# A change to a kernel

A Trainium2 kernel in raw Bass. Each change is traced through the code before it is run; then its result is given, and at the end why.

## The inputs

From the reference program:

~~~python
D_MODEL = 1024
BATCH = 1
SEQ = 256
DEPTH = 2
GRID_W = 64
CTX_LEN = 256
MIX_WIDTH = D_MODEL
RWKV_WIDTH = MIX_WIDTH // 2
CONV_WIDTH = MIX_WIDTH - RWKV_WIDTH
HEAD_SIZE = 64
RWKV_HEADS = RWKV_WIDTH // HEAD_SIZE
DECAY_LORA = 64
ICLR_LORA = 64
GATE_LORA = 128
CONV_K = 3
D_FF = 7 * D_MODEL // 2
N_EXPERTS = 8
TOP_K = 2
N_DENSE = (DEPTH + 1) // 2
N_MOE = DEPTH // 2
DN_ALPHA = (2 * DEPTH) ** 0.25
DN_BETA = (8 * DEPTH) ** -0.25
LN_EPS = 1e-5
GN_EPS = 64e-5
NORM_EPS = 1e-12
PROJ_SIZES = (RWKV_WIDTH, RWKV_WIDTH, RWKV_WIDTH, 2 * DECAY_LORA, 2 * ICLR_LORA, GATE_LORA, CONV_WIDTH, CONV_WIDTH, CONV_WIDTH)
PROJ_COLS = sum(PROJ_SIZES)
SPLIT_IDX = tuple(sum(PROJ_SIZES[:i + 1]) for i in range(len(PROJ_SIZES) - 1))
VALUE_GROUPS = (2, 8)
kernel_name = "hybrid_rwkv7_shortconv_moe_deepnorm_dit"
~~~

The reference program's inputs, by name, type and shape:

~~~text
x: float32 [1, 256, 1024]
c: float32 [1, 1024]
ctx: float32 [1, 256, 1024]
c_ctx: float32 [1024]
w_mod: float32 [2, 1024, 6144]
b_mod: float32 [2, 6144]
w_in: float32 [2, 1024, 3456]
rk_w0: float32 [2, 2, 512]
rk_w2: float32 [2, 2, 64, 512]
rk_a0: float32 [2, 2, 512]
rk_a2: float32 [2, 2, 64, 512]
rk_kk: float32 [2, 512]
rk_ka: float32 [2, 512]
rk_rk: float32 [2, 8, 64]
rk_g2: float32 [2, 128, 512]
rk_lnx_g: float32 [2, 512]
rk_lnx_b: float32 [2, 512]
conv_w: float32 [2, 3, 512]
w_out: float32 [2, 1024, 1024]
ln1_g: float32 [2, 1024]
ln1_b: float32 [2, 1024]
ln2_g: float32 [2, 1024]
ln2_b: float32 [2, 1024]
ffn_w1: float32 [1, 1024, 3584]
ffn_w3: float32 [1, 1024, 3584]
ffn_w2: float32 [1, 3584, 1024]
router_w: float32 [1, 1024, 8]
router_b: float32 [1, 8]
moe_w1: float32 [1, 8, 1024, 3584]
moe_w3: float32 [1, 8, 1024, 3584]
moe_w2: float32 [1, 8, 3584, 1024]
~~~

## The kernel

This version passes the check below. Parts that the changes do not touch are left out, as marked.

~~~python
import concourse.bass as bass
from concourse import mybir
from contextlib import ExitStack
def hybrid_kernel(nc, x, c, ctx, c_ctx, w_mod, b_mod, w_in, rk_w0, rk_w2, rk_a0, rk_a2, rk_kk, rk_ka, rk_rk, rk_g2,
                  rk_lnx_g, rk_lnx_b, conv_w, w_out, ln1_g, ln1_b, ln2_g, ln2_b, ffn_w1, ffn_w3, ffn_w2,
                  router_w, router_b, moe_w1, moe_w3, moe_w2, out):
    fp32 = mybir.dt.float32
    i32 = mybir.dt.int32
    f32r = mybir.dt.float32r
    ALU = mybir.AluOpType
    ACT = mybir.ActivationFunctionType
    AX = mybir.AxisListType
    P = 128
    L = w_mod.shape[0]
    D = x.shape[2]
    KD = D // P
    TC, TL = ctx.shape[1], x.shape[1]
    T = TC + TL
    W = rk_kk.shape[1]
    NP = W // P
    HS = 64
    NH = W // HS
# ... lines 23 to 25 left out
    NE = moe_w1.shape[1]
    DECAY = 0.6065306597126334
    ALPHA = float((2 * L) ** 0.25)
    LN_EPS, GN_EPS = 1e-5, 64e-5
# ... lines 30 to 37 left out
    with es:
        def sb(name, shape, dt=fp32):
            return es.enter_context(nc.sbuf_tensor(name, shape, dt))
        sems = {}
        def sem(name):
            if name not in sems:
                sems[name] = es.enter_context(nc.semaphore(name))
            return sems[name]
        def wait(eng, name, value):
            if isinstance(value, int) and value <= 0:
                return
            eng.wait_ge(sem(name), value)
        x_store = nc.dram_tensor("x_store", [P, KD, T], fp32).ap()
        n_slots = (NE + TL * 2 // SLOTS) * SLOTS
# ... lines 52 to 57 stand in the diff
        above = sb("above", [P, P])
        ident_c = sb("ident_c", [P, HS])
        level_c = sb("level_c", [P, 2, 6, HS])
        par = sb("par", [P, L, P])
        ccol = sb("ccol", [P, 2 * KD])
        csig = sb("csig", [P, 2 * KD])
        cs = sb("cs", [P, 2 * KD + 30])
        mc = sb("mc", [P, L, 2, 6 * KD])
        one_ka = sb("one_ka", [P, L, NP])
        qm = sb("qm", [P, 2 * NP * NT])
        qt = sb("qt", [P, 2 * NP * NT])
        e1 = sb("e1", [P, 2, NP, NT])
        e2 = sb("e2", [P, 2, NP, NT])
        fac = sb("fac", [P, 2, NP, 4])
        COLS = {}
        at = 0
        for nm, n in (("b_mod", 6 * KD), ("w0", 2 * NP), ("a0", 2 * NP), ("kk", NP), ("ka", NP), ("rk", NP),
                      ("lnxg", NP), ("lnxb", NP), ("conv", 3 * NP), ("ln1g", KD), ("ln1b", KD), ("ln2g", KD),
# ... lines 76 to 79 left out
        def pcol(l, nm, i=0):
            return par[:, l, COLS[nm] + i:COLS[nm] + i + 1]
# ... lines 82 to 87 left out
        arena = sb("arena", [P, SIZE])
# ... lines 89 to 92 left out
        def area(off, *dims):
            n = 1
            for d in dims:
                n *= d
            assert off + n <= SIZE, (off, n)
            v = arena[:, off:off + n]
            if len(dims) == 1:
                return v
            names = "abcdef"[:len(dims)]
            return v.rearrange(f"p ({' '.join(names)}) -> p {' '.join(names)}", **dict(zip(names, dims)))
        same = area(o_rest + 8192, 8, P)
        level = area(o_rest + 8192 + 8 * P, 6, P)
        tri = area(o_rest + 8192 + 14 * P, 4, P)
        X = area(o_x, KD, T)
# ... lines 107 to 109 left out
        MIX = area(o_mix, KD, T)
        xrows = area(o_mix, NT, D)
        w2z = area(o_mix, 2, 2, W)
        g2 = area(o_mix, W)
# ... lines 114 to 116 left out
        VTK = area(o_hb, NT, NP, P)
        RATE1 = area(o_hb + 2048, NP, T)
        V = area(o + 4096, NP, T)
# ... lines 120 to 123 left out
        Y = area(o + 16384, NP, T)
        CC = area(o + 18432, NP, T)
        U = area(o + 20480, NP, T)
        GD = area(o + 22528, T)
# ... lines 128 to 135 left out
        MC = area(o_stage + 3584, NP, HS)
        AR = [area(o + 23040, NP, 2, P), area(o + 24064, NP, 2, P), area(o_stage + 2560, NP, 2, P)]
        mt = area(o_mix + 1536, NP, HS)
        wk = []
        for q in range(2):
            b = o_ring + q * 6144
            wk.append({
                "S1": [area(b, 4, HS), area(b + 256, 4, HS)], "S2": [area(b + 512, 4, 2, HS), area(b + 1024, 4, 2, HS)],
                "BK": [area(b + 1536, 4, P), area(b + 2048, 4, P)], "LC": area(b + 2560, 4, HS),
                "LM": area(b + 2816, 6, 4, HS), "T": [area(b + 4352, 4, HS), area(b + 4608, 4, HS)],
                "XT": area(b + 4864, 2, 2 * P), "TF": area(b + 5376, 2, P), "ZI": area(b + 5632, 2, P),
# ... lines 147 to 153 stand in the diff
        RTB = area(o + 12288, NP, T)
        RSQ = area(o + 14336, NP, T)
        RRS = area(o + 2048, NP, T)
        FS = area(o + 16384, 2, T)
        FP = area(o + 17408, 2, T)
        FACC = area(o + 18432, KD, T)
        HT = area(o_ln, 2, T)
# ... lines 161 to 166 left out
        ps = es.enter_context(nc.psum_tensor("bank", [P, 8, 512], fp32))
        bank = [ps[:, i, :] for i in range(8)]
# ... lines 169 to 269 left out
        def halves(d):
            return (slice(0, HS), slice(HS, P)) if d == 0 else (slice(HS, P), slice(0, HS))
        def half(i):
            return slice(HS * i, HS * i + HS)
        def blk(i):
            return slice(32 * i, 32 * i + 32)
# ... lines 276 to 288 left out
                    un += st_ % 4 != 3 or i_ < 2
                    updates[l_, st_, i_] = un
        UTOT = [updates[l_, 7, 3] for l_ in range(L)]
        def CTOK(l, ct):
            both = l < L - 1 or NP <= ct < 3 * NP + 2
# ... lines 294 to 299 stand in the diff
        NC = len(CHUNKS)
        rw = sb("rw", [P, KD, NE])
        rb = sb("rb", [P, NE])
        o_m = o_ring + 14 * UNIT
        table_at = [o_m + 5888]
# ... lines 305 to 338 left out
        assert o_ring + MRING * MUNIT <= o_m and table_at[0] <= o_ln, (table_at, o_ln)
# ... lines 340 to 356 left out
        def spans(b, s):
            n = CHUNKS[s][1]
            if n == 1024:
                return [(ps[:, b:b + 2, :].rearrange("p b n -> p (b n)")[:, 0:768], slice(0, 768))]
            return [(bank[b][:, 0:n // 2], slice(0, n // 2)), (bank[b + 1][:, 0:n // 4], slice(n // 2, n // 2 + n // 4))]
        def turned(b, s):
            n = CHUNKS[s][1] // 512 * 3
            return ps[:, b:b + 2, :].rearrange("p b (f n) -> p (b f) n", n=P)[:, 0:n], n
# ... lines 365 to 398 left out
        def results(eng, i, wide, narrow):
# ... lines 400 to 403 left out
            for q in narrow:
                eng.dma_start(y[NS_A:SLOTS, 256 * q:256 * q + 256], YS[blk(q), 512:768]).then_inc(sem("m_yo"), 16)
# ... lines 406 to 418 left out
        def moe_act(act, ln_act):
# ... lines 420 to 435 left out
            def item(i, more):
# ... lines 437 to 451 left out
                act.activation(YS, ps[:, 6:8, :].rearrange("p b n -> p (b n)")[:, 0:768], ACT.Copy).then_inc(sem("m_ys"), 1)
# ... lines 453 to 472 left out
        def moe_dve(dve, ln_dve, modulate, link):
# ... lines 474 to 491 left out
            tt(chosen, one_hot[:, 0], one_hot[:, 1], ALU.add).then_inc(sem("chosen"), 1)
# ... lines 493 to 495 left out
            ps = pk(3, 3, NE)
# ... lines 497 to 548 left out
            for m in range(KD):
                dve.wait_ge(sem("m_sc"), m // 2 + 1)
                stt(out=X[:, m, TC:T], in0=pk(m // 2, 2, TL)[:, m % 2], scalar=mc[:, 1, 1, 5 * KD + m:5 * KD + m + 1],
                    in1=X[:, m, TC:T], op0=ALU.mult, op1=ALU.add).then_inc(sem("z"), 1)
            ln_dve(3, slice(TC, T))
        def moe_pe(pe, ln_pe):
            mm = nc.tensor.matmul
# ... lines 556 to 570 left out
            ps = pk(3, 3, NE)
# ... lines 572 to 575 left out
            mm(ps[:, 2], ones_t, chosen[:, 1], start=False, stop=True).then_inc(sem("rank_mm"), 1)
# ... lines 577 to 661 left out
            ln_pe(3, slice(TC, T))
            for t in range(2):
                for h in range(2):
                    n = 2 * t + h
                    for k in range(4):
                        if t == 0:
                            pe.wait_ge(sem("ln_x"), 3 * KD + 4 * h + k + 1)
                        ins = nc.tensor.transpose(bank[n][:, k * P:(k + 1) * P], X[:, 4 * h + k, TC + P * t:TC + P * (t + 1)],
# ... lines 670 to 689 left out
        def _(pool):
            pc = [0]
            def link(ins):
                pc[0] += 1
                ins.then_inc(sem("pool_chain"), 1)
                pool.wait_ge(sem("pool_chain"), pc[0])
            def blocks(b):
                n, w = P >> b, 1 << b
                v = same[:, b, :].rearrange("p (n w) -> p n w", w=w)
                link(nc.gpsimd.memset(same[:, b, :], 1.0))
# ... lines 700 to 704 left out
            link(nc.gpsimd.tensor_copy(keep[:, 0], same[:, 0, :]))
            nc.gpsimd.memset(cs[:], 0.0).then_inc(sem("consts"), 1)
            link(nc.gpsimd.memset(mean_w[:], 1.0 / D))
            link(nc.gpsimd.memset(same[:, 7, :], 1.0))
            for b in range(1, 7):
                blocks(b)
            for b in range(6):
                link(nc.gpsimd.tensor_tensor(level[:, b, :], same[:, b + 1, :], same[:, b, :], ALU.subtract))
            for i in range(2):
                link(nc.gpsimd.tensor_copy(ident_c[half(i), :], keep[half(i), 0, half(i)]))
            for i, b in ((1, 6), (2, 7)):
                link(nc.gpsimd.tensor_copy(keep[:, i], same[:, b, :]))
            for i, (base, cm, st) in enumerate(((-1, -1, 1), (-1, 1, -1), (0, -1, 1), (0, 1, -1))):
                v = tri[:, i, :]
                link(nc.gpsimd.memset(v, 1.0))
                ins = nc.gpsimd.affine_select(out=v, in_=v, compare_op=ALU.is_ge, fill=0.0, base=base,
# ... lines 721 to 726 stand in the diff
                for i in range(2):
                    link(nc.gpsimd.tensor_tensor(level_c[half(i), d], level[half(i), :, half(i)],
                                                 tri[half(i), d:d + 1, half(i)].to_broadcast([HS, 6, HS]), ALU.mult))
            pool.sem_inc(sem("consts"), 1)
            for l in range(L):
# ... lines 732 to 736 left out
                nc.gpsimd.tensor_tensor(Qflat, Qflat, qm[:].unsqueeze(2).to_broadcast([P, 2 * NP * NT, P + 1]),
# ... lines 738 to 743 left out
                for st in range(8):
                    d, cn = st // 4, 8 * l + st
                    for k in range(6):
                        for q in range(2):
                            w, n = wk[q], 2 * cn + q + 1
                            if k == 0:
                                pool.wait_ge(sem("act_lc"), n)
                                wait(pool, "dve_t0", n - 2)
                                nc.gpsimd.tensor_tensor(w["LM"][:, 0], w["LC"],
                                                        level_c[:, d, 0, None].to_broadcast([P, 4, HS]), ALU.mult) \
# ... lines 754 to 756 left out
                            nc.gpsimd.tensor_tensor(w["LM"][:, k], w["LC"],
                                                    level_c[:, d, k, None].to_broadcast([P, 4, HS]), ALU.mult) \
# ... lines 759 to 761 left out
                rtok = LTOK(l)
                pool.wait_ge(sem("bonus_in"), NP * (l + 1))
                for i, k in enumerate(list(range(NP, KD)) + list(range(NP))):
# ... lines 765 to 767 left out
                    nc.gpsimd.tensor_tensor(HL[k][:, rtok], MIX[:, k, rtok], HH[k][:, rtok], ALU.subtract) \
# ... lines 769 to 774 left out
            pool.wait_ge(sem("mix"), NP * L)
# ... lines 776 to 778 left out
        def _(act):
            def load_params(l):
                if l:
                    wait(act, "par_T", l)
                srcs = [(b_mod[l], "b_mod"), (rk_w0[l], "w0"), (rk_a0[l], "a0"), (rk_kk[l], "kk"), (rk_ka[l], "ka"),
                        (rk_rk[l], "rk"), (rk_lnx_g[l], "lnxg"), (rk_lnx_b[l], "lnxb"), (conv_w[l], "conv"),
# ... lines 785 to 801 left out
            for k in range(KD):
                act.wait_ge(sem("xT"), k + 1)
                act.activation(X[:, k, :], bank[k % 4][:], ACT.Copy).then_inc(sem("xT_act"), 1)
# ... lines 805 to 807 left out
                act.activation(mrow[:], bank[mod_bank[m]][:], ACT.Copy).then_inc(sem("mod_rows"), 1)
            def ln_act(n, tok, l, g, b):
                for k in range(KD):
                    act.wait_ge(sem("ln_d"), KD * n + k + 1)
                    if k >= 2 or n:
# ... lines 813 to 819 stand in the diff
                       .then_inc(sem("ln_x"), 1)
            def hi_parts(n):
                for k in range(KD):
                    act.wait_ge(sem("h_ready"), KD * n + k + 1)
                    act.activation(HH[k][:, :], HT[:, k % 2], ACT.Copy).then_inc(sem("h_hi"), 1)
            mod_rows(0)
            for l in range(L):
                dst = [R[:, i] for i in range(NP)] + [K[:, i] for i in range(NP)] + [V[:, i] for i in range(NP)] + \
                      [WD, AD, GD] + [CB[:, i] for i in range(NP)] + [CC[:, i] for i in range(NP)]
# ... lines 829 to 833 left out
                for ct in range(NCT):
                    if 0 <= ct - 16 < 2 * NP:
# ... lines 836 to 838 left out
                        act.activation(mrow[:], bank[6][:], ACT.Sigmoid, bias=pcol(l, "w0", i)).then_inc(sem("lora_sig"), 1)
                    if ct < len(dst):
                        act.wait_ge(sem("proj_mm"), NCT * l + ct + 1)
                        f = {3 * NP: ACT.Tanh, 3 * NP + 2: ACT.Sigmoid}.get(ct, ACT.Copy)
                        tok = CTOK(l, ct)
                        act.activation(dst[ct][:, tok], bank[ct % 4][:, tok], f).then_inc(sem("proj_act"), 1)
# ... lines 845 to 848 left out
                    if ct == 2:
                        act.wait_ge(sem("xa"), 2 * l + 1)
                        act.dma_start(x_store, X).then_inc(sem("x_out"), 16)
# ... lines 852 to 857 left out
                    if ct == NCT - 2:
                        act.wait_ge(sem("q_in"), l + 1)
                        act.activation(e1[:].rearrange("p d j t -> p (d j t)"), qm[:], ACT.Exp, scale=-DECAY)
                        act.activation(e2[:].rearrange("p d j t -> p (d j t)"), qt[:], ACT.Exp, scale=-DECAY) \
# ... lines 862 to 867 left out
                    if (ct - 12) % 3 == 0 and 0 <= (ct - 12) // 3 < NP:
                        j = (ct - 12) // 3
                        act.wait_ge(sem("kk_ss"), NP * l + j + 1)
                        act.activation(tmp_k(j), tmp_k(j), ACT.Sqrt).then_inc(sem("kk_norm"), 1)
                if l == 0:
                    mod_rows(2)
                for i in range(2 * NP):
# ... lines 875 to 878 left out
                    act.activation(tmp[:, j % 2] if d == 0 else RATE1[:, j], bank[4 + i % 3][:], ACT.Sigmoid,
                                   bias=pcol(l, "a0", d * NP + j)).then_inc(sem("lora_sig"), 1)
                act.wait_ge(sem("prep_done"), l + 1)
                act.dma_start(g2, rk_g2[l]).then_inc(sem("g2_load"), 16)
                def stage(cn, st):
# ... lines 884 to 889 left out
                    act.activation(EX[:, 2], Q[:, d, :, tj, excl], ACT.Exp, scale=s).then_inc(sem("ex"), 1)
                def corner(st, q):
# ... lines 892 to 896 left out
                    act.activation(lc, sc[:, :, :, 0:HS], ACT.Copy).then_inc(sem("act_lc"), 1)
# ... lines 898 to 901 left out
                def product(st, k):
                    cn = 8 * l + st
                    for q in range(2):
                        act.wait_ge(sem("pe_x"), (5 * cn + k - 1) * 2 + q + 1)
                        act.activation(wk[q]["XT"], ps[:, 4 * q:4 * q + 2, 0:2 * P], ACT.Copy).then_inc(sem("act_xs"), 1)
                def z_in(st, z, q):
                    act.wait_ge(sem("pe_zi"), 4 * (8 * l + st) + 2 * z + q + 1)
                    act.activation(wk[q]["ZI"], ps[:, 4 * q + 2:4 * q + 4, 2 * P:3 * P], ACT.Copy).then_inc(sem("act_zi"), 1)
                def z_out(st, z, q):
                    i = z if st < 4 else 1 - z
                    act.wait_ge(sem("pe_z"), 4 * (8 * l + st) + 2 * z + q + 1)
                    act.activation(wk[q]["ZS"][half(i)].rearrange("s h p n -> s h (p n)"),
                                   ps[half(i), 4 * q + 2:4 * q + 4, 3 * P:4 * P], ACT.Copy).then_inc(sem("act_z"), 1)
                def turned_last(st, q):
                    act.wait_ge(sem("pe_tt"), 2 * (8 * l + st) + q + 1)
                    act.activation(wk[q]["TF"], ps[:, 4 * q:4 * q + 2, P:2 * P], ACT.Copy).then_inc(sem("act_t5"), 1)
# ... lines 918 to 928 left out
                for st in range(8):
# ... lines 930 to 940 left out
                    elif st == 6:
                        act.wait_ge(sem("x_out"), 16 * (l + 1))
                        act.wait_ge(sem("ex"), 8 * (l + 1))
                        act.dma_start(X, x_store).then_inc(sem("x_in"), 16)
                    if st == 7:
                        act.wait_ge(sem("conv"), NP * (l + 1))
                        for k in range(NP, KD):
                            act.activation(HH[k][:, LTOK(l)], MIX[:, k, LTOK(l)], ACT.Copy).then_inc(sem("mix_hi"), 1)
# ... lines 949 to 963 left out
                    z_in(st, 0, 1)
                for z in range(2):
                    for q in range(2 if z else 0):
                        z_in(7, 1, q)
# ... lines 968 to 985 stand in the diff
                s0 = split_of[("out", l, 0)]
                for u in range(1, KD // 2):
                    split_hi(act, s0 + u)
                if l == 0:
# ... lines 990 to 993 left out
                if l == 0:
                    act.wait_ge(sem("slot_0"), 1)
                    for rows in (slot_x, slot_y):
                        act.dma_start(rows.rearrange("(i s) d -> s i d", s=SLOTS),
                                      area(o_mix, 1, D)[0:SLOTS].to_broadcast([SLOTS, n_slots // SLOTS, D])) \
# ... lines 999 to 1018 left out
                    ln_act(1, slice(0, T), 0, "ln2g", "ln2b")
            moe_act(act, ln_act)
        @block.vector
        def _(dve):
            ch = [0]
            def link(ins):
                ch[0] += 1
                ins.then_inc(sem("dve_chain"), 1)
                dve.wait_ge(sem("dve_chain"), ch[0])
# ... lines 1028 to 1033 left out
            def params(l):
                dve.wait_ge(sem("par_T"), l + 1)
                link(nc.vector.tensor_copy(par[:, l, :], bank[4][:, 0:P]))
                nc.vector.tensor_scalar(one_ka[:, l, :], par[:, l, COLS["ka"]:COLS["ka"] + NP], -1.0, 1.0,
                                        ALU.mult, ALU.add).then_inc(sem("par"), 1)
# ... lines 1039 to 1041 left out
            def mod_cols(m):
# ... lines 1043 to 1045 left out
                for i in range(4):
                    c0 = 16 * part + 8 * (i // 2) + i % 2
                    src = bank[b][:, i * P:(i + 1) * P].rearrange("p (q s) -> p q s", s=32)[:, :, 0:2]
                    bias = par[:, l, c0:c0 + 7:2].unsqueeze(2).to_broadcast([P, 4, 2])
                    dst = mc[:, l, :, c0:c0 + 7:2].rearrange("p s q -> p q s")
                    ins = nc.vector.tensor_tensor(dst, src, bias, ALU.add)
# ... lines 1052 to 1055 left out
                else:
                    c1 = KD if part == 0 else 4 * KD
                    nc.vector.tensor_scalar(mc[:, l, :, c1:c1 + KD], mc[:, l, :, c1:c1 + KD], 1.0, None, ALU.add) \
# ... lines 1059 to 1062 left out
            def modulate(l, n, shift, scale, streams, first, cut_):
                for k in range(KD):
# ... lines 1065 to 1067 left out
                    for s in streams:
                        tok = slice(TC, T) if s else slice(0, TC)
                        wait(dve, first[0], first[1] + k + 1)
                        ins = nc.vector.tensor_scalar(dst[:, tok], X[:, k, tok],
                                                      mc[:, l, s, scale * KD + k:scale * KD + k + 1],
                                                      mc[:, l, s, shift * KD + k:shift * KD + k + 1], ALU.mult, ALU.add)
# ... lines 1074 to 1079 left out
                tok = slice(TC if streams == (1,) else 0, T)
                nc.vector.tensor_scalar(X[:, :, tok], X[:, :, tok], ALPHA, None, ALU.mult).then_inc(sem("xa"), 1)
            def ln_dve(n, tok):
                dve.wait_ge(sem("ln_mean"), n + 1)
                for k in range(KD):
# ... lines 1085 to 1096 stand in the diff
                dve.wait_ge(sem("mod_cols"), 3 * l + 1)
                modulate(l, 2 * l, 0, 1, (0, 1), ("xT_act", 0) if l == 0 else ("ln_x", KD * (2 * l - 1)), True)
                s0 = split_of[("in", l, 0)]
                def conv(j):
                    stt = nc.vector.scalar_tensor_tensor
                    m, ctok = MIX[:, NP + j], LTOK(l)
                    dve.wait_ge(sem("proj_u"), NP * l + j + 1)
                    link(nc.vector.tensor_scalar(m[:, ctok], U[:, j, ctok], pcol(l, "conv", NP + j), None, ALU.mult))
# ... lines 1105 to 1108 left out
                    for tap, dst, src in ((0, 1, 0), (2, 0, 1)):
                        for mr, ur, n in rows:
                            link(stt(out=mr[:, :, dst:n - 1 + dst], in0=ur[:, :, src:n - 1 + src],
                                     scalar=pcol(l, "conv", tap * NP + j), in1=mr[:, :, dst:n - 1 + dst],
                                     op0=ALU.mult, op1=ALU.add))
                    nc.vector.tensor_tensor(m[:, ctok], m[:, ctok], CB[:, j, ctok], ALU.mult).then_inc(sem("conv"), 1)
                for ct in range(NCT):
# ... lines 1116 to 1118 left out
                    if j >= 0:
                        dve.wait_ge(sem("proj_mm"), NCT * l + ct + 1)
                        dve.wait_ge(sem("proj_act"), (5 * NP + 3) * l + 4 * NP + 3 + j + 1)
                        tok = CTOK(l, ct)
                        nc.vector.tensor_tensor(U[:, j, tok], CC[:, j, tok], bank[ct % 4][:, tok], ALU.mult) \
# ... lines 1124 to 1126 left out
                    if 0 <= ct - 16 < 2 * NP:
# ... lines 1128 to 1131 left out
                        for t in range(NT):
                            ins = nc.vector.tensor_tensor_scan(Q[:, d, j, t, 1:P + 1], ones_t,
                                                               mrow[:, t * P:(t + 1) * P], 0.0, ALU.mult, ALU.add)
# ... lines 1135 to 1140 left out
                    if (ct - 8) % 3 == 0 and 0 <= (ct - 8) // 3 < NP:
                        j = (ct - 8) // 3
                        dve.wait_ge(sem("proj_act"), (5 * NP + 3) * l + NP + j + 1)
                        nc.vector.tensor_scalar(KKN[:, j], K[:, j], pcol(l, "kk", j), None, ALU.mult) \
# ... lines 1145 to 1150 left out
                    if (ct - 13) % 3 == 0 and 0 <= (ct - 13) // 3 < NP:
                        j = (ct - 13) // 3
                        dve.wait_ge(sem("kk_norm"), NP * l + j + 1)
                        link(nc.vector.reciprocal(tmp_k(j), tmp_k(j)))
                        nc.vector.tensor_tensor(KKN[:, j], KKN[:, j], tmp_k(j), ALU.mult).then_inc(sem("kk_done"), 1)
                def rates(d, j, a):
                    dve.wait_ge(sem("lora_sig"), 4 * NP * l + 2 * NP + NP * d + j + 1)
                    ins = nc.vector.tensor_scalar(KDIR[:, d, j], a, pcol(l, "ka", j), one_ka[:, l, j:j + 1],
                                                  ALU.mult, ALU.add)
# ... lines 1160 to 1178 left out
                def stage_keys(st):
                    d, cn = st // 4, 8 * l + st
                    tok = slice(TILE(st) * P, (TILE(st) + 1) * P)
# ... lines 1182 to 1187 left out
                def stage_reads(st):
                    cn = 8 * l + st
                    tok = slice(TILE(st) * P, (TILE(st) + 1) * P)
# ... lines 1191 to 1216 left out
                        nc.vector.tensor_tensor(wk[q]["T"][cn % 2], wk[q]["T"][cn % 2],
                                                ident_c[:, None].to_broadcast([P, 4, HS]), ALU.add) \
                            .then_inc(sem("dve_t0"), 1)
                def level_t(st, k):
                    cn = 8 * l + st
                    for q in range(2):
# ... lines 1223 to 1230 left out
                        nc.vector.tensor_tensor(t_, t_, u_, ALU.add).then_inc(sem("dve_t"), 1)
                def read_out(st, z, q):
# ... lines 1233 to 1235 left out
                    tok = slice(TILE(st) * P + HS * i, TILE(st) * P + HS * i + HS)
                    dve.wait_ge(sem("pe_y"), 4 * ybefore[l, st] + 2 * z + q + 1)
                    for h in range(2):
                        y_ = Y[half(h), 2 * q:2 * q + 2, tok]
# ... lines 1240 to 1245 left out
                def state(st, z, q):
# ... lines 1247 to 1250 left out
                    if z:
                        link(nc.vector.tensor_tensor(mt[:, pq], m_, m_new, ALU.add))
                        ins = nc.vector.tensor_tensor(m_, mt[:, pq], fac[:, st // 4, pq, st % 4].unsqueeze(2)
                                                      .to_broadcast([P, 2, HS]), ALU.mult)
                    elif st % 4:
                        ins = nc.vector.tensor_tensor(m_, m_, m_new, ALU.add)
# ... lines 1257 to 1259 left out
                def bonus(j):
                    rtok = LTOK(l)
                    dve.wait_ge(sem("staged"), 8 * l + 4)
                    link(nc.vector.tensor_tensor(RTB[:, j, rtok], KDIR[:, 0, j, rtok], KDIR[:, 1, j, rtok], ALU.add))
                    nc.vector.scalar_tensor_tensor(out=RTB[:, j, rtok], in0=R[:, j, rtok], scalar=pcol(l, "rk", j),
                                                   in1=RTB[:, j, rtok], op0=ALU.mult, op1=ALU.mult) \
                      .then_inc(sem("bonus_in"), 1)
# ... lines 1267 to 1274 left out
                for st in range(8):
# ... lines 1276 to 1308 left out
                    if st >= 4:
                        bonus(st - 4)
# ... lines 1311 to 1313 left out
                        read_out(7, z, q)
                rtok = LTOK(l)
                dve.wait_ge(sem("y_done"), YTOT[l])
                for j in range(NP):
                    dve.wait_ge(sem("gn_mm"), NP * l + j + 1)
# ... lines 1319 to 1340 stand in the diff
                for ct in range(KD):
                    dve.wait_ge(sem("out_mm"), KD * l + ct + 1)
                    for s in ((0, 1) if l < L - 1 else (1,)):
                        tok = slice(TC, T) if s else slice(0, TC)
                        ins = nc.vector.scalar_tensor_tensor(out=X[:, ct, tok], in0=bank[(ct + 2) % 4][:, tok],
                                                             scalar=mc[:, l, s, 2 * KD + ct:2 * KD + ct + 1],
                                                             in1=X[:, ct, tok], op0=ALU.mult, op1=ALU.add)
                    ins.then_inc(sem("z"), 1)
                ln_dve(2 * l, LTOK(l))
                if l == 0:
                    modulate(0, 1, 3, 4, (0, 1), ("ln_x", 0), True)
                    def acc(g):
                        for m in range(KD):
# ... lines 1354 to 1357 left out
                            else:
                                if m == 0:
                                    wait(dve, "ffn_acc", KD * g)
                                nc.vector.tensor_tensor(FACC[:, m], FACC[:, m], src, ALU.add).then_inc(sem("ffn_acc"), 1)
# ... lines 1362 to 1385 left out
                    for m in range(KD):
                        for s in (0, 1):
                            tok = slice(TC, T) if s else slice(0, TC)
                            ins = nc.vector.scalar_tensor_tensor(out=X[:, m, tok], in0=FACC[:, m, tok],
                                                                 scalar=mc[:, 0, s, 5 * KD + m:5 * KD + m + 1],
                                                                 in1=X[:, m, tok], op0=ALU.mult, op1=ALU.add)
                        ins.then_inc(sem("z"), 1)
                    ln_dve(1, slice(0, T))
            moe_dve(dve, ln_dve, modulate, link)
        @block.tensor
        def _(pe):
            mm, mm_t = nc.tensor.matmul, nc.tensor.transpose
# ... lines 1398 to 1411 left out
            def mod_first():
                pe.wait_ge(sem("c_silu"), 1)
                for u in range(8):
# ... lines 1415 to 1418 left out
                    for k in range(KD):
                        ins = mm(bank[6][32 * q:32 * q + 32, 256 * half:256 * half + 256], cs[:, 2 * k:2 * k + 32], wv[:, k, :],
                                 start=(k == 0), stop=(k == KD - 1))
                    ins.then_inc(sem("mod_mm"), 1)
            def mod_step(key):
                for m, k in beside.get(key, ()):
# ... lines 1425 to 1429 left out
                    for q in range(4):
                        ins = mm(bank[mod_bank[m]][32 * q:32 * q + 32, :], cs[:, 2 * k:2 * k + 32], wv[:, q],
# ... lines 1432 to 1438 left out
                                              ident)
                ins.then_inc(sem("mod_T"), 1)
            def ln_pe(n, tok):
                for k in range(KD):
# ... lines 1443 to 1452 stand in the diff
            for l in range(L):
                n_act = 5 * NP + 3
                for ct in range(NCT):
                    key = ("in", l, ct // 2)
                    wait_split(pe, key)
                    wh, wl = split_views(key)
                    tok, col = CTOK(l, ct), slice((ct % 2) * P, (ct % 2 + 1) * P)
# ... lines 1460 to 1464 left out
                    for k in range(KD):
                        if ct == 0:
                            pe.wait_ge(sem("h_lo"), KD * 2 * l + k + 1)
                        ins = three(bank[ct % 4][:, tok], [((wh[:, k, col], wl[:, k, col]), (HH[k][:, tok], HL[k][:, tok]))],
                                    k == 0, k == KD - 1)
                    ins.then_inc(sem("proj_mm"), 1)
                    if (ct - 10) % 3 == 0 and 0 <= (ct - 10) // 3 < NP:
# ... lines 1472 to 1475 left out
                        mm(bank[4 + j % 2][:], heads, tmp_k(j), start=True, stop=True).then_inc(sem("kk_mm"), 1)
# ... lines 1477 to 1480 left out
                    if 0 <= ct - 15 < 2 * NP:
# ... lines 1482 to 1486 left out
                        mm(bank[6][:], w2z[:, 0, i // NP, i % NP * P:(i % NP + 1) * P], WD, start=True, stop=True) \
                            .then_inc(sem("lora_mm"), 1)
                def rate(i):
                    n, d, j = 4 * NP * l + 2 * NP + i, i // NP, i % NP
                    pe.wait_ge(sem("lora_sig"), n - 2 if i >= 3 else 4 * NP * l + 2 * NP)
                    mm(bank[4 + i % 3][:], w2z[:, 1, d, j * P:(j + 1) * P], AD, start=True, stop=True) \
# ... lines 1493 to 1499 left out
                for t in range(NT):
                    for j in range(NP):
                        ins = nc.tensor.transpose(bank[t][:, j * P:(j + 1) * P], V[:, j, t * P:(t + 1) * P], ident)
                    ins.then_inc(sem("vT"), 1)
                def score(st, q):
# ... lines 1505 to 1512 left out
                    for j in range(2):
                        for p in range(2):
                            for i, h in ((0, 0), (1, 1), (0, 1), (1, 0)):
                                c = 256 * p + P * j
                                ins = mm(bank[b + h][half(i), c:c + HS * nar].rearrange("s (a n) -> s a n", a=nar),
# ... lines 1518 to 1569 left out
                def enter_state(st, z, q):
                    cn, i = 8 * l + st, z if st < 4 else 1 - z
                    zi = [pk(4 * q + 2 + h, 8, HS)[half(h), 4:6] for h in range(2)]
                    y_ = [pk(4 * q + 2 + h, 8, HS)[half(h), i:4:2] for h in range(2)]
# ... lines 1574 to 1612 left out
                def read(st, z, q):
                    cn, i = 8 * l + st, z if st < 4 else 1 - z
                    w, y_ = wk[q], [pk(4 * q + 2 + h, 8, HS)[half(h), i:4:2] for h in range(2)]
                    m_, tok = pk(4 * q + 2, 8, HS), VTK[half(i), TILE(st), 2 * q:2 * q + 2]
# ... lines 1617 to 1627 left out
                    for p, h in pairs:
                        mm(m_[half(h), 4 + p], w["BK"][cn % 2][half(i), 2 + p, half(h)], tok[:, p, half(h)],
                           start=(p == 0), stop=False, skip_group_check=True)
                    for p, h in pairs:
                        ins = mm(m_[half(h), 4 + p], w["BK"][cn % 2][half(i), p, half(h)], w["ZS"][half(i), h, p],
# ... lines 1633 to 1688 left out
                    for q in range(2):
                        solve(7, z, q)
                    for q in range(2):
                        read(7, z, q)
# ... lines 1693 to 1719 stand in the diff
                    wait_split(pe, key)
                    wh, wl = split_views(key)
                    col = slice((ct % 2) * P, (ct % 2 + 1) * P)
                    if ct >= 4:
                        wait(pe, "z", 2 * KD * l + ct - 3)
                    for i in range(KD):
# ... lines 1726 to 1728 left out
                        ins = three(bank[(ct + 2) % 4][:, rtok], [((wh[:, k, col], wl[:, k, col]), (HH[k][:, rtok], HL[k][:, rtok]))],
# ... lines 1730 to 1732 left out
                if l == 0:
                    NG = FF // 256
                    s0 = split_of[("w1", 0, 0)]
                    for key, _ in splits[s0:s0 + 3 * NG]:
# ... lines 1737 to 1739 left out
                        if kind == "w2":
                            wait(pe, "ffn_glo", 2 * g + 2)
                            for m in range(KD):
                                wait(pe, "ffn_acc", KD * g + m - 2)
                                col = slice(m * P, (m + 1) * P)
# ... lines 1745 to 1750 left out
                        for f in (2 * g, 2 * g + 1):
                            wait(pe, "ffn_s" if kind == "w1" else "ffn_g", f - 1)
                            col = slice((f % 2) * P, (f % 2 + 1) * P)
# ... lines 1754 to 1762 left out
                    ln_pe(1, slice(0, T))
# ... lines 1764 to 1783 left out
~~~

## The check

Each version is built for the chip and then run in the instruction-level simulator with its race detector on. The run must end, and the outputs must be finite and agree with the reference within bounds. A version can fail by a data race, a semaphore race, a deadlock, NaN or inf, wrong values, a read of memory that it has not written, or a refusal by the build. The simulator fills memory that was never written with NaN and refuses most reads of bytes that still belong to an earlier tile.

## Change 1, to the kernel above

~~~diff
--- before.py
+++ after.py
@@ -52,6 +52,7 @@
         slot_x = nc.dram_tensor("slot_x", [n_slots, D], fp32).ap()
         slot_y = nc.dram_tensor("slot_y", [n_slots, D], fp32).ap()
         mean_w = sb("mean_w", [P, P])
+        spread = sb("spread", [P, P])
         keep = sb("keep", [P, 3, P])
         ident, heads, ones_t = keep[:, 0, :], keep[:, 1, :], keep[:, 2, :]
         tri_c = sb("tri_c", [P, 4, HS])
@@ -147,7 +148,7 @@
                 "ZS": area(b + 5888, 2, 2, HS)})
         o_ln = SIZE - 2048
         SQ = area(o_ln, 2, T)
-        RSTD = area(o_ln + 1024, T)
+        var_t = area(o_ln + 1024, T)
         mrow = sb("mrow", [P, 512])
         par_rows = area(o_rest, P)
         crow = area(o_rest + P, P)[0:2 * KD]
@@ -294,6 +295,9 @@
             return slice(0, T) if both else slice(TC, T)
         def LTOK(l):
             return slice(TC, T) if l == L - 1 else slice(0, T)
+        def quarter(tok, q):
+            n = (tok.stop - tok.start) // 4
+            return slice(tok.start + n * q, tok.start + n * q + n)
         def tmp_k(j):
             return tmp[:, j % 2]
         NI = NE + TL * 2 // SLOTS
@@ -721,6 +725,12 @@
                                               pattern=[[st, P]], channel_multiplier=cm)
                 link(ins)
             link(nc.gpsimd.tensor_copy(above[:], tri[:, 0]))
+            link(nc.gpsimd.memset(spread[:], 1.0 / 16))
+            of_head = same[:, 4, :].rearrange("p (q h n) -> p q h n", q=4, h=2)[:, :, :, 0]
+            for q in (1, 2, 3):
+                link(nc.gpsimd.tensor_tensor(of_head[:, 0], of_head[:, 0], of_head[:, q], ALU.add))
+            by_head = spread[:].rearrange("p (h n) -> p h n", h=2)
+            link(nc.gpsimd.tensor_tensor(by_head, by_head, of_head[:, 0].unsqueeze(2).to_broadcast([P, 2, HS]), ALU.mult))
             for i in range(2):
                 link(nc.gpsimd.tensor_copy(tri_c[half(i)], tri[half(i), :, half(i)]))
             for d in range(2):
@@ -813,7 +823,8 @@
                         wait(act, "ln_vmm", KD * n + k - 1)
                     act.activation(SQ[:, k % 2, tok], X[:, k, tok], ACT.Square).then_inc(sem("ln_sq"), 1)
                 act.wait_ge(sem("ln_ve"), n + 1)
-                act.activation(RSTD[:, tok], RSTD[:, tok], ACT.Sqrt).then_inc(sem("ln_std"), 1)
+                w = (tok.stop - tok.start) // 4
+                act.activation(var_t[:, 0:w], var_t[:, 0:w], ACT.Sqrt).then_inc(sem("ln_std"), 1)
                 for k in range(KD):
                     act.wait_ge(sem("ln_norm"), KD * n + k + 1)
                     act.activation(X[:, k, tok], X[:, k, tok], ACT.Identity, bias=pcol(l, b, k), scale=pcol(l, g, k)) \
@@ -968,18 +979,18 @@
                     for q in range(2):
                         z_out(7, z, q)
                 rtok = LTOK(l)
+                w = (rtok.stop - rtok.start) // 4
                 act.wait_ge(sem("y_done"), YTOT[l])
                 for j in range(NP):
                     act.wait_ge(sem("gn_d"), NP * l + j + 1)
                     act.activation(RSQ[:, j, rtok], Y[:, j, rtok], ACT.Square).then_inc(sem("gn_sq"), 1)
                 split_hi(act, split_of[("out", l, 0)])
+                act.wait_ge(sem("gn_ve"), l + 1)
+                act.activation(var_t[:, 0:4 * w], var_t[:, 0:4 * w], ACT.Sqrt).then_inc(sem("gn_std"), 1)
                 for j in range(NP):
-                    act.wait_ge(sem("gn_ve"), NP * l + j + 1)
-                    act.activation(RRS[:, j, rtok], RRS[:, j, rtok], ACT.Sqrt).then_inc(sem("gn_std"), 1)
-                for j in range(NP):
-                    act.wait_ge(sem("gn_norm"), NP * l + j + 1)
-                    act.activation(Y[:, j, rtok], Y[:, j, rtok], ACT.Identity, bias=pcol(l, "lnxb", j),
-                                   scale=pcol(l, "lnxg", j)).then_inc(sem("gn_aff"), 1)
+                    act.wait_ge(sem("bonus"), NP * l + j + 1)
+                    act.activation(RTB[:, j, rtok], RTB[:, j, rtok], ACT.Identity, bias=pcol(l, "lnxb", j)) \
+                       .then_inc(sem("gn_aff"), 1)
                 for k in range(NP):
                     act.wait_ge(sem("mix"), NP * l + k + 1)
                     act.activation(HH[k][:, rtok], MIX[:, k, rtok], ACT.Copy).then_inc(sem("mix_hi"), 1)
@@ -1085,12 +1096,15 @@
                     nc.vector.tensor_tensor(X[:, k, tok], X[:, k, tok], bank[4][:, tok], ALU.subtract) \
                       .then_inc(sem("ln_d"), 1)
                 wait(dve, "ln_vmm", KD * (n + 1))
-                nc.vector.tensor_scalar(RSTD[:, tok], bank[5][:, tok], LN_EPS, None, ALU.add).then_inc(sem("ln_ve"), 1)
+                w = (tok.stop - tok.start) // 4
+                nc.vector.tensor_scalar(var_t[:, 0:w], bank[5][:, 0:w], LN_EPS, 32.0 * 32.0, ALU.add, ALU.mult).then_inc(sem("ln_ve"), 1)
                 dve.wait_ge(sem("ln_std"), n + 1)
-                link(nc.vector.reciprocal(RSTD[:, tok], RSTD[:, tok]))
+                nc.vector.reciprocal(var_t[:, 0:w], var_t[:, 0:w]).then_inc(sem("ln_inv"), 1)
                 wait(dve, "ln_sq", KD * (n + 1))
+                dve.wait_ge(sem("ln_rstd"), n + 1)
                 for k in range(KD):
-                    nc.vector.tensor_tensor(X[:, k, tok], X[:, k, tok], RSTD[:, tok], ALU.mult).then_inc(sem("ln_norm"), 1)
+                    x_ = X[:, k, tok].rearrange("p (q n) -> p q n", q=4)
+                    nc.vector.tensor_tensor(x_, x_, ps[:, 4:8, 0:w], ALU.mult).then_inc(sem("ln_norm"), 1)
             mod_cols(0)
             dve.wait_ge(sem("consts"), 2)
             for l in range(L):
@@ -1319,22 +1333,27 @@
                     nc.vector.scalar_tensor_tensor(out=Y[:, j, rtok], in0=bank[j % 2][:, rtok], scalar=-1.0 / HS,
                                                    in1=Y[:, j, rtok], op0=ALU.mult, op1=ALU.add).then_inc(sem("gn_d"), 1)
                 for j in range(NP):
-                    dve.wait_ge(sem("gn_vmm"), NP * l + j + 1)
-                    nc.vector.tensor_scalar(RRS[:, j, rtok], bank[2 + j % 2][:, rtok], 1.0 / HS, GN_EPS, ALU.mult, ALU.add) \
-                      .then_inc(sem("gn_ve"), 1)
+                    dve.wait_ge(sem("bonus_mm"), NP * l + j + 1)
+                    nc.vector.tensor_tensor(RTB[:, j, rtok], V[:, j, rtok], bank[4 + j][:, rtok], ALU.mult) \
+                      .then_inc(sem("bonus"), 1)
+                dve.wait_ge(sem("gn_vmm"), NP * (l + 1))
+                w = (rtok.stop - rtok.start) // 4
+                nc.vector.tensor_scalar(var_t[:, 0:4 * w], bank[2][:, 0:4 * w], 1.0 / HS, GN_EPS, ALU.mult, ALU.add) \
+                  .then_inc(sem("gn_ve"), 1)
+                dve.wait_ge(sem("gn_std"), l + 1)
+                nc.vector.reciprocal(var_t[:, 0:4 * w], var_t[:, 0:4 * w]).then_inc(sem("gn_inv"), 1)
+                dve.wait_ge(sem("gn_sq"), NP * (l + 1))
+                dve.wait_ge(sem("gn_rstd"), l + 1)
                 for j in range(NP):
-                    dve.wait_ge(sem("gn_std"), NP * l + j + 1)
-                    link(nc.vector.reciprocal(RRS[:, j, rtok], RRS[:, j, rtok]))
-                    dve.wait_ge(sem("gn_sq"), NP * l + j + 1)
-                    nc.vector.tensor_tensor(Y[:, j, rtok], Y[:, j, rtok], RRS[:, j, rtok], ALU.mult) \
-                      .then_inc(sem("gn_norm"), 1)
+                    y_ = Y[:, j, rtok].rearrange("p (q n) -> p q n", q=4)
+                    nc.vector.tensor_tensor(y_, y_, ps[:, 0:4, w * j:w * j + w], ALU.mult).then_inc(sem("gn_norm"), 1)
                 for j in range(NP):
-                    dve.wait_ge(sem("bonus_mm"), NP * l + j + 1)
-                    link(nc.vector.tensor_tensor(RTB[:, j, rtok], V[:, j, rtok], bank[4 + j % 2][:, rtok], ALU.mult))
+                    dve.wait_ge(sem("gn_norm"), NP * l + j + 1)
                     dve.wait_ge(sem("gn_aff"), NP * l + j + 1)
-                    link(nc.vector.tensor_tensor(Y[:, j, rtok], Y[:, j, rtok], RTB[:, j, rtok], ALU.add))
-                    dve.wait_ge(sem("gate_mm"), NP * (l + 1))
-                    nc.vector.tensor_tensor(MIX[:, j, rtok], Y[:, j, rtok], bank[(6, 7, 0, 1)[j]][:, rtok], ALU.mult) \
+                    link(nc.vector.scalar_tensor_tensor(out=Y[:, j, rtok], in0=Y[:, j, rtok], scalar=pcol(l, "lnxg", j),
+                                                        in1=RTB[:, j, rtok], op0=ALU.mult, op1=ALU.add))
+                    dve.wait_ge(sem("gate_mm"), NP * l + j + 1)
+                    nc.vector.tensor_tensor(MIX[:, j, rtok], Y[:, j, rtok], bank[4 + j][:, rtok], ALU.mult) \
                       .then_inc(sem("mix"), 1)
                 wait(dve, "mod_cols", 3 * l + 3)
                 dve.wait_ge(sem("x_in"), 16 * (l + 1))
@@ -1443,10 +1462,17 @@
                     pe.wait_ge(sem("z"), KD * n + k + 1)
                     ins = mm(bank[4][:, tok], mean_w[:], X[:, k, tok], start=(k == 0), stop=(k == KD - 1))
                 ins.then_inc(sem("ln_mean"), 1)
+                w = (tok.stop - tok.start) // 4
                 for k in range(KD):
                     pe.wait_ge(sem("ln_sq"), KD * n + k + 1)
-                    mm(bank[5][:, tok], mean_w[:], SQ[:, k % 2, tok], start=(k == 0), stop=(k == KD - 1)) \
-                        .then_inc(sem("ln_vmm"), 1)
+                    for q in range(4):
+                        ins = mm(bank[5][blk(q), 0:w], mean_w[:, 0:32], SQ[:, k % 2, quarter(tok, q)], start=(k == 0),
+                                 stop=(k == KD - 1))
+                    ins.then_inc(sem("ln_vmm"), 1)
+                pe.wait_ge(sem("ln_inv"), n + 1)
+                for q in range(4):
+                    ins = mm(bank[4 + q][:, 0:w], ones_t[blk(q), :], var_t[blk(q), 0:w], start=True, stop=True)
+                ins.then_inc(sem("ln_rstd"), 1)
             mod_first()
             mod_turn(0)
             pe.wait_ge(sem("consts"), 2)
@@ -1693,27 +1719,30 @@
                 rtok = LTOK(l)
                 pe.wait_ge(sem("y_done"), YTOT[l])
                 pe.wait_ge(sem("state_done"), UTOT[l])
+                w = (rtok.stop - rtok.start) // 4
                 for j in range(NP):
                     if j >= 2:
                         wait(pe, "gn_d", NP * l + j - 1)
                     mm(bank[j % 2][:, rtok], heads, Y[:, j, rtok], start=True, stop=True).then_inc(sem("gn_mm"), 1)
                 for j in range(NP):
+                    pe.wait_ge(sem("bonus_in"), NP * l + j + 1)
+                    mm(bank[4 + j][:, rtok], heads, RTB[:, j, rtok], start=True, stop=True).then_inc(sem("bonus_mm"), 1)
+                for j in range(NP):
                     pe.wait_ge(sem("gn_sq"), NP * l + j + 1)
-                    if j >= 2:
-                        wait(pe, "gn_ve", NP * l + j - 1)
-                    mm(bank[2 + j % 2][:, rtok], heads, RSQ[:, j, rtok], start=True, stop=True).then_inc(sem("gn_vmm"), 1)
+                    for q in range(4):
+                        ins = mm(bank[2][blk(q), w * j:w * j + w], keep[:, 1, 48:80], RSQ[:, j, quarter(rtok, q)], start=True,
+                                 stop=True)
+                    ins.then_inc(sem("gn_vmm"), 1)
                 pe.wait_ge(sem("g2_load"), 16 * (l + 1))
-                pe.wait_ge(sem("gn_d"), NP * (l + 1))
                 for j in range(NP):
-                    mm(bank[(6, 7, 0, 1)[j]][:, rtok], g2[:, j * P:(j + 1) * P], GD[:, rtok], start=True, stop=True) \
+                    pe.wait_ge(sem("bonus"), NP * l + j + 1)
+                    mm(bank[4 + j][:, rtok], g2[:, j * P:(j + 1) * P], GD[:, rtok], start=True, stop=True) \
                         .then_inc(sem("gate_mm"), 1)
-                for j in range(NP):
-                    pe.wait_ge(sem("bonus_in"), NP * l + j + 1)
-                    if j >= 2:
-                        wait(pe, "mix", NP * l + j - 1)
-                    mm(bank[4 + j % 2][:, rtok], heads, RTB[:, j, rtok], start=True, stop=True) \
-                        .then_inc(sem("bonus_mm"), 1)
-                pe.wait_ge(sem("gn_ve"), NP * (l + 1))
+                pe.wait_ge(sem("gn_inv"), l + 1)
+                for q in range(4):
+                    ins = mm(bank[q][:, 0:4 * w], spread[blk(q), :], var_t[blk(q), 0:4 * w], start=True, stop=True)
+                ins.then_inc(sem("gn_rstd"), 1)
+                pe.wait_ge(sem("gn_norm"), NP * (l + 1))
                 pe.wait_ge(sem("xa"), 2 * l + 1)
                 for ct in range(KD):
                     key = ("out", l, ct // 2)
~~~

### Trace

1. Hunks in order.
 - Allocation: `spread` [128,128] fp32, 512 bytes per partition. `RSTD` becomes `var_t` at `o_ln + 1024`, 512 floats.
 - `quarter(tok, q)` cuts a token range into four.
 - Pool: builds `spread` from `same[:, 4, :]`, before the second `consts`.
 - ACT LN: Sqrt on `var_t[:, 0:w]`.
 - ACT group norm: one Sqrt of 4w columns; `RTB` gets the bias after `bonus`.
 - DVE LN: scaled variance, `ln_inv`, wait on `ln_rstd`, multiply by banks 4 to 7.
 - DVE group norm: bonus moved forward (banks 4+j), one variance pass from bank 2, `gn_inv`, `gn_rstd`, multiply by banks 0 to 3, gate from bank 4+j.
 - PE LN: variance in four partition blocks of bank 5, then four K=32 matmuls to banks 4 to 7.
 - PE group norm: the same idea, in bank 2 and then banks 0 to 3; bonus and gate share banks 4 to 7; the final wait is `gn_norm`.

2. Does `spread` hold what the matmul needs? `same[:, 4, :]` is 1 where p//16 == n//16. With q=4, h=2, n=16, `of_head[p,q,h]` is column 32q+16h, so it is 1 when p//16 == 2q+h. After adding q = 1, 2, 3, `of_head[:, 0]` is 1 when (p//16)%2 == h. `by_head` has 64 columns per h, so `spread[p,m]` = 1/16 when (p//16)%2 == m//64. Each Pool step is linked.

3. Does changing columns 0 and 16 of `same[:, 4]` hurt a later reader? `level` was subtracted and `keep` copied before it; the following lines read `tri` and `level` only. PE has `pe.wait_ge(sem("consts"), 2)` before layer 0, after the last linked write of `spread`. No reader is exposed.

4. LN variance, n=0, tok 0:512, w=128. For each k, q writes `bank[5][blk(q), 0:128]` from `mean_w[:, 0:32]` and tokens 128q to 128q+127. Accumulation groups are open in all four quadrants at once. The Trainium skill's PSUM page makes the zero region bank × written quadrants, so `start` at k=0 in one quadrant leaves the others alone. `ln_vmm` rises once per k, on the last q; matmuls complete in order. At k=7 it is 8, matching `KD * (n + 1)`. All 128 partitions are written, hence no NaN enters `var_t`. For n=2, tok is 256:512 and w=64; quarter 3 is 448:512.

5. LN arithmetic: (v+eps)*1024, square root 32·std, reciprocal 1/(32·std). `ones_t[blk(q), :]` sums 32 equal rows, giving 1/std on all 128 partitions of bank 4+q. `x_` is [128,4,w] and `ps[:, 4:8, 0:w]` is [128,4,w]; quarter q meets bank 4+q. There is one PSUM input. `ps` is reassigned inside `moe_dve` and `moe_pe`, which is local to those functions; `ln_dve` keeps the kernel's tensor.

6. LN ordering. Bank 4 was read by the `ln_d` subtractions: PE's rstd waits `ln_inv`, behind `ln_ve`, behind `ln_vmm`, behind `ln_sq`, behind all `ln_d`. Bank 5's reader is `ln_ve`, which precedes the ACT Sqrt and `ln_inv`. DVE's own read of `var_t` after ACT has `ln_std`. The four K=32 matmuls are in different row tiles, where one shared bank would collide; their banks 4, 5, 6, 7 differ. Prior readers of 6 and 7 for the first LN in layer 0 are the gate multiplies, and each mean matmul waits `z`, which DVE raises after `mix`.

7. After LN, can PE overwrite banks 4 to 7 while `ln_norm` reads them? The first projection waits `h_lo` k+1 for each k through 7, which needs `ln_x`, so every norm is past. The final transposes use banks 0 to 3. `mod_bank` and where `mod_step` runs are left out; whether a modulation accumulates in bank 6 or 7 across an LN cannot be read here.

8. Group norm variance. `keep[:, 1, 48:80]` is `heads` columns 48 to 79: 16 of head 0, 16 of head 1. So partitions 32q to 32q+15 hold head 0 for quarter q and the next 16 hold head 1. Columns are w*j: at l=0, 0, 128, 256, 384, ending at 512, one bank. Each is a lone start/stop matmul, so a later `start` clears bits and leaves data. At l=1, w=64 and 4w=256. With `spread`, the 16 matching rows times 1/16 return the value; bank q, columns w*j, matches `y_`.

9. Group norm banks. Bonus j=0..3 writes 4 to 7 after `y_done` and `state_done`, whose DVE reads cover the last use of banks 6 and 7; ACT copies of 4 and 5 precede the solve and read that feed them. Gate j waits `bonus` NP*l+j+1, so the read of bank 4+j is over. Rstd writes 0 to 3 after `gn_inv`; readers of 0 and 1 (`gn_d`) and 2 (`gn_ve`) are behind it. Output projection ct=0 writes bank 2 only after all of `gn_norm`.

10. `g2` is `area(o_mix, W)`, the same 512 floats as `MIX[:, 0]`. The DVE wait fell from all gates to `NP * l + j + 1`. Does the j=0 write of `MIX[:, 0]` overrun gate 1 to 3 reading `g2`? DVE has already passed `gn_rstd` l+1, raised by a matmul issued after all four gates. The skill's TensorE page states that matmuls start and complete in program order. That closes the suspicion.

11. Cycle hunt. PE: gn_mm, bonus_mm, gn_vmm, gate, rstd. DVE: gn_d, bonus, gn_ve, gn_inv, norm, final. ACT: gn_sq, Sqrt, bias, mix copies. PE's gn_vmm needs `gn_sq` alone; gate needs `bonus`, raised before DVE waits `gn_vmm`; `gn_inv` needs ACT's Sqrt, which needs `gn_ve` only. ACT's bias needs `bonus`, already raised. Final counts at l=1: `gn_ve` 2, `gn_std` 2, `gn_vmm` 8, `gn_norm` 8. No cycle appears.

12. Same-engine hazards. `Y` after `gn_norm` is read behind a wait on `gn_norm`; the fused multiply-add is linked before the gate multiply. `RTB` is written by DVE after matmul j has read it, by ACT after `bonus`, and read after `gn_aff`. Value: Yn·g + (bonus + b), as before. `var_t` in the group norm uses 512 floats at `o_ln + 1024`, clear of `HT` and `SQ`; other tenants may stand in left-out lines. The prior PE read of it is ordered by `ln_rstd` or `gn_rstd` on DVE.

13. Weighing: nothing printed fails. The riskiest new access is the DVE write to `MIX[:, 0]` over `g2`, closed by `dve.wait_ge(sem("gn_rstd"), l + 1)`. What remains is unseen modulation bank use around banks 6 and 7. The forecast is a pass.

Verdict before the run: it passes the check (chance of passing: 79 in 100).

### Result

The version passed the check. It also gave the right result on a Trainium2 chip.

## Why change 1 passed

A near version failed with a data race:

~~~text
PsumBankConflict: PSUM bank conflict (core 0): PE WRITE(bank) and the earlier PE WRITE(bank) both use PSUM bank 2, partitions 0-31, and nothing orders them: the earlier instruction is PE instruction #3636 and engine PE is only synchronized with PE instructions through #3631. PSUM collision: two Tensor Engine matmuls from different row tiles (stationary operands at SBUF partitions 0 and 32, tiling mode 32x128) write the same PSUM bank quadrant (partitions 0-127 and 0-127) without ordering. The PE array runs different row tiles of one tiling mode concurrently; on trn2 this is NRT error 1004 (PSUM_COLLISION) at 4 or more fp32 columns per matmul and silently wrong sums at 1-2 columns.
[cut]
~~~

From that version to this one (the hunks that bear on the fault; 2 others are left out):

~~~diff
--- before.py
+++ after.py
@@ -1104,5 +1104,6 @@
                 dve.wait_ge(sem("ln_rstd"), n + 1)
                 for k in range(KD):
-                    nc.vector.tensor_tensor(X[:, k, tok], X[:, k, tok], bank[4][:, tok], ALU.mult).then_inc(sem("ln_norm"), 1)
+                    x_ = X[:, k, tok].rearrange("p (q n) -> p q n", q=4)
+                    nc.vector.tensor_tensor(x_, x_, ps[:, 4:8, 0:w], ALU.mult).then_inc(sem("ln_norm"), 1)
             mod_cols(0)
             dve.wait_ge(sem("consts"), 2)
@@ -1332,22 +1333,26 @@
                     nc.vector.scalar_tensor_tensor(out=Y[:, j, rtok], in0=bank[j % 2][:, rtok], scalar=-1.0 / HS,
                                                    in1=Y[:, j, rtok], op0=ALU.mult, op1=ALU.add).then_inc(sem("gn_d"), 1)
+                for j in range(NP):
+                    dve.wait_ge(sem("bonus_mm"), NP * l + j + 1)
+                    nc.vector.tensor_tensor(RTB[:, j, rtok], V[:, j, rtok], bank[4 + j][:, rtok], ALU.mult) \
+                      .then_inc(sem("bonus"), 1)
                 dve.wait_ge(sem("gn_vmm"), NP * (l + 1))
-                var_ = var_t[:, 0:rtok.stop - rtok.start]
-                nc.vector.tensor_scalar(var_, bank[2][:, 0:rtok.stop - rtok.start], 1.0 / HS, GN_EPS, ALU.mult, ALU.add) \
+                w = (rtok.stop - rtok.start) // 4
+                nc.vector.tensor_scalar(var_t[:, 0:4 * w], bank[2][:, 0:4 * w], 1.0 / HS, GN_EPS, ALU.mult, ALU.add) \
                   .then_inc(sem("gn_ve"), 1)
                 dve.wait_ge(sem("gn_std"), l + 1)
-                nc.vector.reciprocal(var_, var_).then_inc(sem("gn_inv"), 1)
+                nc.vector.reciprocal(var_t[:, 0:4 * w], var_t[:, 0:4 * w]).then_inc(sem("gn_inv"), 1)
+                dve.wait_ge(sem("gn_sq"), NP * (l + 1))
+                dve.wait_ge(sem("gn_rstd"), l + 1)
                 for j in range(NP):
-                    dve.wait_ge(sem("gn_sq"), NP * l + j + 1)
-                    dve.wait_ge(sem("gn_rstd"), NP * l + j + 1)
-                    nc.vector.tensor_tensor(Y[:, j, rtok], Y[:, j, rtok], bank[2 + j % 2][:, rtok], ALU.mult) \
-                      .then_inc(sem("gn_norm"), 1)
+                    y_ = Y[:, j, rtok].rearrange("p (q n) -> p q n", q=4)
+                    nc.vector.tensor_tensor(y_, y_, ps[:, 0:4, w * j:w * j + w], ALU.mult).then_inc(sem("gn_norm"), 1)
                 for j in range(NP):
-                    dve.wait_ge(sem("bonus_mm"), NP * l + j + 1)
-                    link(nc.vector.tensor_tensor(RTB[:, j, rtok], V[:, j, rtok], bank[4 + j % 2][:, rtok], ALU.mult))
+                    dve.wait_ge(sem("gn_norm"), NP * l + j + 1)
                     dve.wait_ge(sem("gn_aff"), NP * l + j + 1)
-                    link(nc.vector.tensor_tensor(Y[:, j, rtok], Y[:, j, rtok], RTB[:, j, rtok], ALU.add))
-                    dve.wait_ge(sem("gate_mm"), NP * (l + 1))
-                    nc.vector.tensor_tensor(MIX[:, j, rtok], Y[:, j, rtok], bank[(6, 7, 0, 1)[j]][:, rtok], ALU.mult) \
+                    link(nc.vector.scalar_tensor_tensor(out=Y[:, j, rtok], in0=Y[:, j, rtok], scalar=pcol(l, "lnxg", j),
+                                                        in1=RTB[:, j, rtok], op0=ALU.mult, op1=ALU.add))
+                    dve.wait_ge(sem("gate_mm"), NP * l + j + 1)
+                    nc.vector.tensor_tensor(MIX[:, j, rtok], Y[:, j, rtok], bank[4 + j][:, rtok], ALU.mult) \
                       .then_inc(sem("mix"), 1)
                 wait(dve, "mod_cols", 3 * l + 3)
@@ -1467,5 +1472,5 @@
                 pe.wait_ge(sem("ln_inv"), n + 1)
                 for q in range(4):
-                    ins = mm(bank[4][:, quarter(tok, q)], ones_t[blk(q), :], var_t[blk(q), 0:w], start=True, stop=True)
+                    ins = mm(bank[4 + q][:, 0:w], ones_t[blk(q), :], var_t[blk(q), 0:w], start=True, stop=True)
                 ins.then_inc(sem("ln_rstd"), 1)
             mod_first()
@@ -1721,4 +1726,7 @@
                     mm(bank[j % 2][:, rtok], heads, Y[:, j, rtok], start=True, stop=True).then_inc(sem("gn_mm"), 1)
                 for j in range(NP):
+                    pe.wait_ge(sem("bonus_in"), NP * l + j + 1)
+                    mm(bank[4 + j][:, rtok], heads, RTB[:, j, rtok], start=True, stop=True).then_inc(sem("bonus_mm"), 1)
+                for j in range(NP):
                     pe.wait_ge(sem("gn_sq"), NP * l + j + 1)
                     for q in range(4):
@@ -1727,22 +1735,12 @@
                     ins.then_inc(sem("gn_vmm"), 1)
                 pe.wait_ge(sem("g2_load"), 16 * (l + 1))
-                pe.wait_ge(sem("gn_d"), NP * (l + 1))
                 for j in range(NP):
-                    mm(bank[(6, 7, 0, 1)[j]][:, rtok], g2[:, j * P:(j + 1) * P], GD[:, rtok], start=True, stop=True) \
+                    pe.wait_ge(sem("bonus"), NP * l + j + 1)
+                    mm(bank[4 + j][:, rtok], g2[:, j * P:(j + 1) * P], GD[:, rtok], start=True, stop=True) \
                         .then_inc(sem("gate_mm"), 1)
                 pe.wait_ge(sem("gn_inv"), l + 1)
-                for j in range(NP):
-                    if j >= 2:
-                        wait(pe, "gn_norm", NP * l + j - 1)
-                    for q in range(4):
-                        ins = mm(bank[2 + j % 2][:, quarter(rtok, q)], spread[blk(q), :], var_t[blk(q), w * j:w * j + w], start=True,
-                                 stop=True)
-                    ins.then_inc(sem("gn_rstd"), 1)
-                for j in range(NP):
-                    pe.wait_ge(sem("bonus_in"), NP * l + j + 1)
-                    if j >= 2:
-                        wait(pe, "mix", NP * l + j - 1)
-                    mm(bank[4 + j % 2][:, rtok], heads, RTB[:, j, rtok], start=True, stop=True) \
-                        .then_inc(sem("bonus_mm"), 1)
+                for q in range(4):
+                    ins = mm(bank[q][:, 0:4 * w], spread[blk(q), :], var_t[blk(q), 0:4 * w], start=True, stop=True)
+                ins.then_inc(sem("gn_rstd"), 1)
                 pe.wait_ge(sem("gn_norm"), NP * (l + 1))
                 pe.wait_ge(sem("xa"), 2 * l + 1)
~~~

The easiest place to break is the K=32 broadcast. Its weights `ones_t[blk(q), :]` and `spread[blk(q), :]` start at partitions 0, 32, 64 and 96, so the four matmuls are different row tiles, and each writes all 128 output partitions. The skill's PSUM page says different row tiles may not write one bank × quadrant at the same time, and the message states the same rule. This version gives each tile its own bank: `bank[4 + q][:, 0:w]` in the layer norm and `bank[q][:, 0:4 * w]` in the group norm. DVE then reads across banks through `ps[:, 4:8, 0:w]` and `ps[:, 0:4, w * j:w * j + w]`.

The near version wrote `bank[2 + j % 2][:, quarter(rtok, q)]`: different columns, one bank. The message names bank 2, stationary partitions 0 and 32 and outputs 0-127, so the pair is likely q=0 and q=1 of j=0 there. Its `bank[4][:, quarter(tok, q)]` broke the same rule later in layer 0 (not run to that point).

Using banks 0 to 3 together took banks 0 and 1 from the gate; this version puts both gate and bonus in `bank[4 + j]`, and the `bonus` waits order that reuse. The variance matmuls do share bank 5 or 2, but take the full K and write separate `blk(q)` partitions, which are column tiles.

The trace in hindsight. The forecast was right. Step 6 decided it: it names the four K=32 row tiles, says one shared bank would collide, and finds banks 4 to 7 distinct; steps 8 and 9 place the group norm's tiles in banks 0 to 3. Step 7 covers only the projection and the final transposes, not what follows the first LN. Step 9 names no earlier reader of bank 3 and takes the ACT copies of banks 4 and 5 from order not fully printed. Steps 7 and 12 left modulation banks and other users of `o_ln + 1024` open; the clean run shows no conflict there in the simulator, and the chip result was right.

To carry over. When a matmul is split into K=32 pieces by the partitions of its stationary operand, check that pieces from different row tiles write different PSUM banks or quadrants, or that a wait or an explicit drain orders them; separate columns of one bank do not keep them apart.
